# A change to a kernel

A Trainium2 kernel in raw Bass. Each change is traced through the code before it is run; then its result is given, and at the end why.

## The inputs

From the reference program:

~~~python
D_MODEL = 2048
BATCH = 1
SEQ = 256
DEPTH = 2
MIX_WIDTH = D_MODEL
A_HEAD_DIM = 64
A_WIDTH = 3 * D_MODEL // 8
A_Q_HEADS = A_WIDTH // A_HEAD_DIM
A_KV_HEADS = A_Q_HEADS // 3
A_GROUP = A_Q_HEADS // A_KV_HEADS
A_KV_WIDTH = A_KV_HEADS * A_HEAD_DIM
WINDOW = 128
ATTN_BLOCK = 128
ROPE_THETA = 500000.0
ROT_DIM = A_HEAD_DIM // 4
B_WIDTH = D_MODEL // 4
B_CONV_WIDTH = 31
C_HEAD_DIM = 128
C_HEADS = (MIX_WIDTH - A_WIDTH - B_WIDTH) // C_HEAD_DIM
C_WIDTH = C_HEADS * C_HEAD_DIM
C_CONV_WIDTH = 4
CHUNK = 64
EPS = 1e-6
MAX_POS_OFFSET = 4096
COL_SPLITS = (A_WIDTH, A_KV_WIDTH, A_KV_WIDTH, A_WIDTH,
              2 * B_WIDTH, B_WIDTH,
              3 * C_WIDTH, C_HEADS, C_HEADS, C_WIDTH)
IN_COLS = sum(COL_SPLITS)
EXPAND = 2
D_INNER = EXPAND * D_MODEL
PLE_DIM = 256
N_MIXERS = 2
POOL_WINDOWS = (2, 4, 8, 16)
N_POOL_GROUPS = len(POOL_WINDOWS)
POOL_GROUP_DIM = D_INNER // N_POOL_GROUPS
LRU_HEADS = 16
LRU_BLOCK = D_INNER // LRU_HEADS
CONV_WIDTH = 4
def setup_inputs(seed=0):
    out = dict(first_inputs(seed))
    for name, value in second_inputs(seed + 1).items():
        if name != "x":
            out[name + "_2"] = value
    return out
def setup_inputs(seed=0):
    import zlib
    import numpy as np
    out = dict(_drawn_inputs(seed))
    spreads = {}
    factors = {'norm_w': 2.894,
     'q_norm_w': 8.0,
     'k_norm_w': 8.0,
     'sinks': 18.051,
     'b_conv_b': 5.075,
     'b_ln_w': 8.0,
     'b_ln_b': 8.0,
     'b_pw_b': 6.482,
     'c_onorm_w': 5.056,
     'conv_b_2': 26.952,
     'lru_ba_2': 194.001,
     'lru_bx_2': 64.0,
     'g_ple_in_2': 32.84,
     'g_pre_2': 6.934,
     'g_post_2': 8.0,
     'pool_b_2': 8.0,
     'pool_scale_2': 8.0,
     'lru_wa_2': 4.732,
     'g_ple_out_2': 8.0}
    for name, (base, spread) in spreads.items():
        noise = np.random.default_rng([zlib.crc32(name.encode()), seed]).standard_normal(out[name].shape)
        drawn = base * np.exp(spread * noise) if base else spread * noise
        out[name] = __import__('jax').numpy.asarray(drawn.astype(out[name].dtype))
    for name, factor in factors.items():
        out[name] = (out[name] * factor).astype(out[name].dtype)
    return out
~~~

## The kernel

This version passes the check below. Parts that the changes do not touch are left out, as marked.

~~~python
import numpy as np
import concourse.bass as bass
from concourse import mybir
from contextlib import ExitStack
F32 = mybir.dt.float32
F32R = mybir.dt.float32r
I32 = mybir.dt.int32
ALU = mybir.AluOpType
ACT = mybir.ActivationFunctionType
AX = mybir.AxisListType
# ... lines 11 to 17 stand in the diff
        "chunk", "half", "norm_p", "dn_p", "cf_p", "at_p",
        "hi", "ev_a", "norm_a", "dn_a", "cf_a", "at_a", "y_a", "u_a", "step_a", "post_a",
        "lo", "ev_v", "norm_v", "dn_v", "cf_v", "at_v", "y_v", "x_v", "uc_v", "d_v", "z_v", "step_v", "post_v")
def plan():
    ch = []
    def cols(name, l, c0, n, nkt=16, step=4):
        for k in range(0, nkt, step):
            ch.append((name, l, k, min(step, nkt - k), c0, n))
    for l in range(2):
        for c in (2048, 2560):
            cols("w_in", l, c, 512, step=2 if l == 0 and c == 2048 else 4)
        cols("w_vba", l, 0, 268)
        for c in (3584, 4096, 4608, 5120):
            cols("w_in", l, c, 512)
        cols("w_in", l, 5632, 256, step=8)
        cols("w_in", l, 5900, 512)
        cols("w_in", l, 6412, 256, step=8)
        for c in (3072, 0, 512):
            cols("w_in", l, c, 512)
        cols("w_in", l, 1280, 512)
        cols("b_pw_w", l, 0, 512, nkt=4)
        cols("w_in", l, 1792, 256, step=8)
# ... lines 40 to 42 left out
        for part, gs in ((early, (0, 1)), (soon, (0, 1)), (early + soon, (2,)), (soon + late, (3,))):
            for g in gs:
                for k, n in part:
                    ch.append(("w_out", l, k, n, 512 * g, 512))
    def u(l, g, i):
        cols("w_in_2", l, 1024 * g + 512 * i, 512)
    def z(l, g, i):
        cols("w_in_2", l, 4096 + 1024 * g + 512 * i, 512)
    def o(l, g):
        for i in range(4):
            for k in (0, 4):
                ch.append(("w_out_2", l, 8 * g + k, 4, 512 * i, 512))
    def pool(g):
        for i in range(2):
            for k in (0, 4):
                ch.append(("pool_w_2", g, k, 4, 512 * i, 512))
    def gates(n):
        ch.append(("lru_w", 0, 8 * n, 8, 0, 256))
    def post(l):
        for g in range(2):
            ch.append(("w_ple_2", l, 0, 2, 1024 * g, 1024))
        for g in range(4):
            cols("w_ple_gate_2", l, 512 * g, 512)
    u(0, 0, 0), u(0, 0, 1)
    for g in range(4):
        z(0, g, 0), z(0, g, 1)
        if g > 0:
            o(0, g - 1)
# ... lines 71 to 77 stand in the diff
        if n < 7:
            z(1, n // 2, n % 2)
            u(1, (n + 1) // 2, (n + 1) % 2)
        if n in (2, 4):
            o(1, n // 2 - 1)
        gates(n)
# ... lines 84 to 86 left out
    for k in (0, 4):
        for i in range(4):
            ch.append(("w_out_2", 1, 24 + k, 4, 512 * i, 512))
    post(1)
    return ch
def const_columns():
# ... lines 93 to 111 left out
    for g, w in enumerate((2, 4, 8, 16)):
# ... lines 113 to 115 left out
CHAN = ["norm_w", "b_conv_w", "b_conv_b", "b_ln_w", "b_ln_b", "b_pw_b", "c_conv_w", "c_onorm_w", "g_pre_2",
        "pool_b_2", "pool_scale_2", "conv_w_2", "conv_b_2", "lru_ba_2", "lru_bx_2", "lru_L_2", "g_ple_in_2"]
ROW = ["q_norm_w", "k_norm_w", "sinks", "c_a_log", "c_dt_bias"]
SHAPE = {"norm_w": (2, 2048), "b_conv_w": (2, 31, 512), "b_conv_b": (2, 512), "b_ln_w": (2, 512), "b_ln_b": (2, 512),
# ... lines 120 to 123 left out
def table_order():
    first = ["eps", "norm_w", "ones", "ident", "invf", "b_conv_w", "b_conv_b", "c_conv_w", "c_a_log", "c_dt_bias"]
# ... lines 126 to 133 left out
class Signals:
    def __init__(self, nc, ctx):
        self.sem = {n: ctx.enter_context(nc.semaphore("s_" + n)) for n in SEMS}
        self.count = {}
        self.at = {}
        self.bank = {}
# ... lines 140 to 146 left out
    def to(self, name, *key):
        return self.sem[name], self.at[name, key] if self.final else 1
# ... lines 149 to 159 left out
    def wait_ge(self, sem, value):
        if self.seen.get(id(sem), 0) < value:
            self.seen[id(sem)] = value
            self.e.wait_ge(sem, value)
def rest(n):
    for _ in range(n):
        yield
# ... lines 167 to 181 left out
def program(nc, wall, tab, pos_d, pT_d, xin, xT_d, gpost_d, gplo_d, xsave, out):
    chunks = plan()
    NCH = len(chunks)
    AT, NT = column_table()
    split_at = [c for c in range(NCH) if chunks[c][0] in SPLIT]
    split_no = {c: s for s, c in enumerate(split_at)}
# ... lines 188 to 193 stand in the diff
        W = ctx.enter_context(nc.sbuf_tensor("W", [128, NRAW, SLOT], F32))
        WL = nc.alloc_sbuf_tensor_at("WL", [128, NRAW, SLOT], F32R, offset=nc.sbuf_base - 4 * NRAW * SLOT)
        WH = ctx.enter_context(nc.sbuf_tensor("WH", [128, NSPL, SLOT], F32R))
# ... lines 197 to 202 stand in the diff
        def over(name, off, shape, dt=F32):
            return nc.alloc_sbuf_tensor_at(name, shape, dt, offset=q_at + 4 * off)
        X = over("X", 10240, [128, 2, 2048])
        Y = over("Y", 0, [128, 16, 256])
        X0 = over("X0", 0, [128, 16, 256])
        SQ0 = over("SQ0", 4096, [128, 16, 256])
        O = over("O", 0, [128, 2, 2048])
# ... lines 210 to 215 left out
        PS = ctx.enter_context(nc.psum_tensor("PS", [128, 4096], F32))
        K = Signals(nc, ctx)
        up, to = K.up, K.to
        def tb(name, off=0, n=1):
            return TB[:, AT[name] + off:AT[name] + off + n]
        def tbl(name, n=128):
            return TB[:, AT[name]:AT[name] + n]
        def row(name, l):
            w = SHAPE[name][1]
            return TB[:, AT[name] + l * w:AT[name] + (l + 1) * w]
        def sc(off, n):
            assert off + n <= NQ - 4096, (off, n)
            return Q[:, 4096 + off:4096 + off + n]
        def quad(ap):
            return ap.rearrange("p (u c) -> p u c", u=4)
        def pair(ap):
# ... lines 232 to 238 stand in the diff
                return PS[:, 2048 * (g % 2) + 512 * b:2048 * (g % 2) + 512 * b + 512]
            if g in LAST_G:
                return PS[:, 1024 * (g % 4) + 512 * b:1024 * (g % 4) + 512 * b + 512]
            return PS[:, 1024 * (g % 2) + 512 * b:1024 * (g % 2) + 512 * b + 512]
        def sums(g, b, k):
            v = PS[:, 2048 * (g % 2) + 1024 * b:2048 * (g % 2) + 1024 * b + 1024]
            return v.rearrange("p (i k t) -> p i k t", i=2, k=2)[:, :, k, :]
        def sbank(*key):
            i = K.bank.get(key, 0)
            return PS[:, 2048 + 512 * i:2560 + 512 * i]
        ident, ones = tbl("ident"), tbl("ones")
        NH, NM = AT["ones"] + 128, AT["c_dt_bias"] + 12
# ... lines 251 to 261 left out
        UU, TT_, XX = sc(0, 1536), sc(1536, 1536), sc(3072, 1536)
        TC, UC, XC = TT_[:, 0:768], TT_[:, 768:1536], XX[:, 0:768]
# ... lines 264 to 275 left out
        PTH = nc.alloc_sbuf_tensor_at("PTH", [128, 2, 256], F32R, offset=q_at - 4 * 512)
        ZT = Q[:, 8192:10240].rearrange("p (i c) -> p i c", i=8)
        PU, PA, PB = (Q[:, 18432 + 1088 * k:19520 + 1088 * k].rearrange("p (i c) -> p i c", i=4) for k in range(3))
        RAWL = Q[:, 14336:15372].rearrange("p (i c) -> p i c", i=4)
        UCS = (Q[:, 15372:16396], Q[:, 20512:21536])
# ... lines 281 to 286 stand in the diff
        ng = SM[:, 672:704]
        LEVELS = (4, 8, 16, 32, 64, 128)
        def rb(n):
            return RBT[:, :].unsqueeze(1).to_broadcast([128, n, 256])
        def hl_of(n, kt):
# ... lines 292 to 299 left out
        for c, ch in enumerate(chunks):
            count[ch[0], ch[1]] = c
        za_end = {}
        for c, (name, l, k0, nk, c0, n) in enumerate(chunks):
            if name == "w_in" and c0 == 1792:
                za_end[l] = c
        out_end = [count["w_out", l] for l in range(2)]
        lru_end = max(c for c, ch in enumerate(chunks) if ch[0] == "w_in_2" and ch[1] == 1)
        pool_end = max(c for c, ch in enumerate(chunks) if ch[0] == "w_in_2" and ch[1] == 0)
        gate_end = [count["w_ple_gate_2", l] for l in range(2)]
        ple_end = count["w_ple_2", 0]
        SOON = (0, 4, 6, 10, 14)
        free_h = {}
        for c, (name, l, k0, nk, c0, n) in enumerate(chunks):
            if name == "w_out" and c0 == 1536:
                free_h[l + 1, k0] = c
        H_END = {1: out_end[0], 2: out_end[1], 3: pool_end, 4: gate_end[0], 5: lru_end}
        def sync(e, w):
# ... lines 318 to 320 left out
            for c, (name, l, k0, nk, c0, n) in enumerate(chunks):
# ... lines 322 to 326 left out
                if c >= NRAW:
                    w.wait_ge(*to("chunk", c - NRAW))
                m = nk * n
                e.dma_start(W[:, c % NRAW, 0:m], wall[off:off + 128 * m].rearrange("(p f) -> p f", p=128)).then_inc(
                    *up(f"w{c % NRAW}", c, by=16))
# ... lines 332 to 341 left out
        def tensor(e, w):
# ... lines 343 to 345 left out
            def mm(o, l, r, start=True, stop=True):
                return e.matmul(o, l, r, start=start, stop=stop, skip_group_check=True)
            def side(key, *free):
# ... lines 349 to 353 left out
                K.bank[key] = i
                return PS[:, 2048 + 512 * i:2560 + 512 * i]
            def released(g):
                before = (g - 3, g - 2) if g in (POOL_G[1], LRU_G[1]) else (g - 2,)
                if g in range(LAST_G.start, LAST_G.stop + 2):
                    before = ((LRU_G[-2], LRU_G[-2], LRU_G[-1], LRU_G[-1]) + tuple(LAST_G))[g - LAST_G.start:][:1]
# ... lines 360 to 363 left out
                if g in (POOL_G[0], LRU_G[0]):
# ... lines 365 to 367 left out
            class Group:
                def __init__(self, src, ready, ncols, mode, nk):
# ... lines 370 to 372 left out
                    self.bank = [bank(self.g, b) for b in range(4 if mode == "wide" else 2)]
                def feed(self, kts=None, col=0, half=None):
                    c = here["c"]
                    name, l, k0, nk, c0, n = chunks[c]
                    if c in split_no:
                        s = split_no[c] % NSPL
                        hi, lo = (v[:, i, 0:nk * n].rearrange("p (k n) -> p k n", k=nk)
                                  for v, i in ((WH, s), (WL, c % NRAW)))
                        w.wait_ge(*to("lo", c))
                    else:
                        raw = W[:, c % NRAW, 0:nk * n].rearrange("p (k n) -> p k n", k=nk)
                        w.wait_ge(*to(f"w{c % NRAW}", c))
                    if self.done == 0:
                        released(self.g)
                    kts = range(k0, k0 + nk) if kts is None else kts
                    for kl, kt in enumerate(kts):
# ... lines 389 to 391 left out
                        x = x if isinstance(x, tuple) else (x[:, 0], x[:, 1], x) if c in split_no else x
                        if c not in split_no:
                            passes = ((raw, x),)
                        elif self.mode == "wide":
                            passes = ((lo, x[0]), (hi, x[2].rearrange("p k t -> p (k t)")))
                        else:
                            passes = ((lo, x[0]), (hi, x[1]), (hi, x[0]))
                        for n_p, (wt, s) in enumerate(passes):
                            first = self.done == 0 and n_p == 0
                            last = self.done == self.nk - 1 and n_p == len(passes) - 1
# ... lines 402 to 415 left out
                            if end and half is None:
                                i.then_inc(*up("chunk", c))
# ... lines 418 to 424 left out
                def halves(self, l):
                    c = here["c"]
                    name, _, k0, nk, c0, n = chunks[c]
                    hi, lo = (v[:, i, 0:nk * n].rearrange("p (k n) -> p k n", k=nk)
                              for v, i in ((WH, split_no[c] % NSPL), (WL, c % NRAW)))
                    w.wait_ge(*to("lo", c))
                    for j in range(2):
# ... lines 432 to 436 left out
                        i.then_inc(*(up("chunk", c) if j else up("half", "t0", l)))
# ... lines 438 to 480 left out
            def opening(n, *steps, mode="cm"):
                def factors():
# ... lines 483 to 485 left out
                    mm(b[:, 0:256], ones, SM[:, 704:960]).then_inc(*up("norm_p", n, "rb"))
# ... lines 487 to 494 left out
            def decays(l):
# ... lines 496 to 499 left out
                mm(b[:, 16:28], ones, gs[:, 12:24], start=False).then_inc(*up("dn_p", l, "gc"))
# ... lines 501 to 507 left out
            def delta_net(l):
# ... lines 509 to 511 left out
                for k in range(6):
                    b = side(("dn", l, "ss", k), ("dn_a", l, "ln", k))
                    mm(b, ones, sq[:, 512 * k:512 * k + 512]).then_inc(*up("dn_p", l, "ss", k))
# ... lines 515 to 533 left out
                lo, hi = slice(0, 64), slice(64, 128)
# ... lines 535 to 682 left out
                for k in range(3):
                    b = side(("dn", l, "on", k), ("dn_a", l, "on", k))
                    mm(b, ones, DI[:, 512 * k:512 * k + 512]).then_inc(*up("dn_p", l, "on", k))
# ... lines 686 to 699 left out
            def attention(l):
# ... lines 701 to 748 left out
                for n in range(3):
                    b = side(("at", l, "av", n), ("at_v", l, "av", n))
                    for j in range(2):
                        for q in range(2):
                            h = 4 * n + 2 * j + q
                            o = b[64 * q:64 * q + 64, 256 * j:256 * j + 256]
                            vs = slice(64 * (h // 3), 64 * (h // 3) + 64)
                            mm(o[:, 0:128], av[:, 0, vs], s3[:, h, 0:128], start=(j == 0))
                            mm(o[:, 128:256], av[:, 0, vs], s3[:, h, 128:256], start=False, stop=False)
                            i = mm(o[:, 128:256], av[:, 1, vs], s3[:, h, 256:384], start=False)
# ... lines 759 to 809 left out
            def out_part(l, g, halves=1):
                if l == 0:
                    def ready(kt):
                        return [("y_v", "pool", g, (kt - 8 * g) // 4)]
                else:
                    def ready(kt):
                        n = 2 * g + (kt - 8 * g) // 4
                        return [("y_v", "lru", n, (kt % 4) // 2 if n == 7 else 0)]
                for hf in range(halves):
                    for i in range(4):
                        Group(lambda kt: YS[:, kt - 8 * g], ready, 512, "tm",
                              8 // halves).all()
            def pool_layer():
                assert here["g"] + 1 == POOL_G[0]
# ... lines 824 to 830 left out
                for g in range(4):
                    proj(2, 512, "wide")
                    proj(2, 512, "wide")
                    if g > 0:
                        out_part(0, g - 1)
                    for i in range(2):
                        Group(lambda kt: D[:, kt], lambda kt: [("d_v", g, kt // 4)], 512, "wide",
# ... lines 838 to 861 stand in the diff
                            i.then_inc(*up("chunk", c))
                    here["c"] += 1
                    for _ in range(4):
                        pump()
                assert here["g"] + 1 == LRU_G[0]
# ... lines 867 to 869 left out
                for n in range(8):
# ... lines 871 to 873 left out
                    if n in (2, 4):
                        out_part(1, n // 2 - 1)
                    gates(n)
                    if n == 6:
                        out_part(1, 2)
                proj(4, 512, "wide")
                out_part(1, 3, halves=2)
            def post(l, n):
# ... lines 882 to 892 left out
                g.halves(l)
# ... lines 894 to 900 left out
        def scalar(e, w):
# ... lines 902 to 904 left out
            def act(o, a, f, *sig, lag=0, **k):
                if len(past) > lag:
                    w.wait_ge(*past[-1 - lag])
                sig = sig or ("step_a",)
                e.activation(o, a, f, **k).then_inc(*up(*sig))
                past.append((K.sem[sig[0]], K.count[sig[0]]))
            def lnexp():
                e.preload_act_table_set(LNEXP)
            def high(c):
                if c >= NCH or c not in split_no:
                    return
                s, m = split_no[c], chunks[c][3] * chunks[c][5]
                w.wait_ge(*to(f"w{c % NRAW}", c))
                if s >= NSPL:
                    w.wait_ge(*to("chunk", split_at[s - NSPL]))
                e.activation(WH[:, s % NSPL, 0:m], W[:, c % NRAW, 0:m], ACT.Copy).then_inc(*up("hi", c))
            def tick(again=False):
                if not again:
                    high(here["c"] + NSPL - 1)
# ... lines 924 to 926 left out
            def group(n):
# ... lines 928 to 930 left out
                w.wait_ge(*to("chunk", here["c"] - 1))
# ... lines 932 to 941 left out
            def rstd(sid, o):
                w.wait_ge(*to("norm_v", "sum", sid))
                act(o, SM[:, 8:10], ACT.Ln, scale=1.0 / 2048, bias=tb("eps"))
                act(o, o, ACT.Exp, "norm_a", "rstd", sid, scale=-0.5, bias=0.0)
            def first_sums(dst, g, *ready):
                for r in ready:
                    w.wait_ge(*to(*r))
                for b in range(2):
                    act(dst(b), sums(g, b, 0), ACT.Copy, *(("ev_a", g) if b else ()), lag=b)
# ... lines 951 to 955 left out
            gain = {0: AT["norm_w"], 1: AT["norm_w"] + 16, 2: AT["g_pre_2"], 3: AT["g_ple_in_2"],
                    4: AT["g_pre_2"] + 16, 5: AT["g_ple_in_2"] + 16}
            def turned(n, k, dst, *name):
                w.wait_ge(*to("norm_p", n, k))
                for j in range(2):
                    act(dst[:, k + j, :], sbank("norm", n, k)[:, 256 * j:256 * j + 256], ACT.Copy,
                        "norm_a", n, *name, k + j, scale=TB[:, gain[n] + k + j:gain[n] + k + j + 1], lag=j)
            def upper(n, i):
                if n:
                    w.wait_ge(*to("chunk", H_END[n]))
                for k in (4 * i, 4 * i + 2):
                    turned(n, k, HH, "hh")
            def entry(n):
                def upper_of(k, after):
                    w.wait_ge(*to("chunk", free_h[n, after]))
# ... lines 971 to 1030 left out
            def delta_net(l):
# ... lines 1032 to 1036 left out
                for k in range(6):
                    w.wait_ge(*to("dn_p", l, "ss", k))
                    act(rn[:, 512 * k:512 * k + 512], sbank("dn", l, "ss", k), ACT.Ln, "dn_a", l, "ln", k,
                        scale=1.0, bias=tb("eps"), lag=min(k, 3))
# ... lines 1041 to 1089 left out
                for k in range(3):
                    w.wait_ge(*to("dn_p", l, "on", k))
                    act(KD[:, 512 * k:512 * k + 512], sbank("dn", l, "on", k), ACT.Ln, "dn_a", l, "on", k,
                        scale=1.0 / 128, bias=tb("eps"), lag=k)
                act(KD, KD, ACT.Exp, "dn_a", l, "onr", scale=-0.5, bias=0.0)
            def conformer(l, g):
# ... lines 1096 to 1100 left out
                for m in range(4):
                    wk = TB[:, AT["b_conv_w"] + 124 * l + 120 + m:AT["b_conv_w"] + 124 * l + 121 + m]
                    act(ACC[:, m, :], HB[:, m, 30:286], ACT.Identity, *(("cf_a", l, "acc") if m == 3 else ()),
                        scale=wk, bias=tb("b_conv_b", 4 * l + m), lag=m)
# ... lines 1105 to 1114 left out
                for m in range(4):
                    act(ACC[:, m, :], ACC[:, m, :], ACT.Silu, *(("cf_a", l, "silu") if m == 3 else ()),
                        scale=tb("b_ln_w", 4 * l + m), bias=tb("b_ln_b", 4 * l + m), lag=m)
# ... lines 1118 to 1169 left out
            def block1(l):
# ... lines 1171 to 1177 left out
                else:
                    for i in range(8):
# ... lines 1180 to 1184 left out
                        for k in (2 * i, 2 * i + 1):
                            act(HH[:, k, :], X0[:, k, :], ACT.Copy, "norm_a", 0, "hh", k,
                                scale=TB[:, gain[0] + k:gain[0] + k + 1])
# ... lines 1188 to 1204 left out
                for t in range(2):
                    act(AV[:, 256 * t:256 * t + 256], bank(g, t)[:, 0:256], ACT.Copy, *(("ev_a", g) if t else ()),
                        scale=SM[:, 10 + t:11 + t], lag=t)
# ... lines 1208 to 1218 left out
                for i in range(2):
                    g = group(4)
                    for t in range(2):
                        act(qv[:, t, 512 * i:512 * i + 512], bank(g, t), ACT.Copy, *(("ev_a", g) if t else ()),
                            scale=SM[:, 10 + t:11 + t], lag=t)
# ... lines 1224 to 1227 left out
                for k in (10, 12):
                    w.wait_ge(*to("dn_v", l, "y"))
                    act(YC[:, k - 10:k - 8, 0, :], Y[:, k:k + 2, :], ACT.Copy, "y_a", l, k, lag=k // 2 - 5)
                skip(1)
                group(2)
                def ysplit(k, lag, *ready):
                    w.wait_ge(*to(*ready))
                    act(HH[:, k:k + 2, :], Y[:, k:k + 2, :], ACT.Copy, "y_a", l, k, lag=lag)
# ... lines 1236 to 1250 left out
            def out_part(l, g, halves=1):
                for hf in range(halves):
                    for i in range(4):
                        if g == 3 and hf == halves - 1:
                            if i == 0:
                                finish(here["last"])
                                w.wait_ge(*(to("y_v", "lru", 7, 1) if l else to("y_v", "pool", 3, 1)))
                            load_gain(l, i)
                        gi = group(2 // halves)
                        if g == 0:
                            for t in range(2):
                                act(O[:, t, 512 * i:512 * i + 512], bank(gi, t), ACT.Copy,
                                    *(("ev_a", gi) if t else ()), lag=t)
                        if g == 3 and hf == halves - 1:
                            sumsq(3 + 4 * l, i, JUNK, O, ("ev_v", gi))
            def load_pt(l):
                e.dma_start(Q[:, 21760:22272], pT_d[:, 512 * l:512 * l + 512]).then_inc(*up("pT", l, by=16))
            def upper_pt(l):
                w.wait_ge(*to("pT", l))
                act(PTH[:, :, :], PT, ACT.Copy, "u_a", "pT", l)
            def load_gain(l, i):
                cs = slice(512 * i, 512 * i + 512)
                e.dma_start(GP[:, cs], gpost_d[l:l + 1, cs].to_broadcast([128, 512])).then_inc(
                    *up(f"gpost{i}", l, by=16))
            def load_last_gain(l):
                e.dma_start(GL, gplo_d[l:l + 1, :].to_broadcast([128, 2048])).then_inc(*up("gple", l, by=16))
            def pool_layer():
                def windows(g, i):
# ... lines 1279 to 1281 left out
                    if g:
                        w.wait_ge(*to("chunk", mix_end[g - 1]))
                    src = (PA, PB)[g % 2]
                    act(DH[:, 4 * i:4 * i + 4, :], src[:, :, 16:272], ACT.Copy, "u_a", "d", g, i)
# ... lines 1286 to 1305 left out
                for g in range(4):
                    if g == 1:
                        upper_pt(0)
                    for i in range(2):
# ... lines 1310 to 1312 left out
                        here["gate"] = begin(gate(ZT[:, 4 * i:4 * i + 4, :], gi, "u_a", "z", g, i))
                    if g > 0:
                        out_part(0, g - 1)
                        oend = here["c"] - 1
                    finish(here["win"])
                    for i in range(2):
# ... lines 1319 to 1321 left out
                        w.wait_ge(*to("ev_v", gi))
                        if g:
                            w.wait_ge(*to("chunk", oend))
                        act(YH[:, 4 * i:4 * i + 4, :], ZT[:, 4 * i:4 * i + 4, :], ACT.Copy, "y_a", "pool", g, i)
                    mix_end[g] = here["c"] - 1
# ... lines 1327 to 1333 stand in the diff
                        w.wait_ge(*to("y_v", "lru", n - 2, 0))
                    for k, (dst, bias) in enumerate(((LRU[n % 2][0], "lru_ba_2"), (LRU[n % 2][1], "lru_bx_2"))):
                        if k:
                            w.wait_ge(*to("chunk", gate_chunk[n]))
                        else:
                            w.wait_ge(*to("half", "gate", n))
                        for j in range(4):
                            act(dst[:, 256 * j:256 * j + 256],
                                bank(gi, 2 * k + j // 2)[:, 256 * (j % 2):256 * (j % 2) + 256], ACT.Sigmoid,
                                *((("ev_a", gi) if k else ("u_a", "r", n)) if j == 3 else ()),
                                bias=tb(bias, 4 * n + j), scale=1.0, lag=min(4 * k + j, 3))
                def chain(n):
                    parts = 2 if n == 7 else 1
                    m = 4 // parts
# ... lines 1348 to 1357 stand in the diff
                        w.wait_ge(*to("step_v", "ta", n, k))
                        act(TA[:, c_], TA[:, c_], ACT.Sqrt, "step_a", "rt", n, k)
                    yield from rest(26 if n == 6 else 20 if n == 7 else 9)
                    for k in range(parts):
                        j0 = 4 * (n % 2) + m * k
                        w.wait_ge(*to("z_v", n, k))
                        if n > 1 and k == 0 and n // 2 > 0:
                            w.wait_ge(*to("chunk", o_end[n // 2 - 1]))
                        act(YH[:, j0:j0 + m, :], ZT[:, j0:j0 + m, :], ACT.Copy, "y_a", "lru", n, k)
# ... lines 1367 to 1377 left out
                rstd(6, SM[:, 10:12])
                w.wait_ge(*to("step_v", "ng"))
                e_ = SM[:, 960:992]
                act(e_, ng, ACT.Abs)
                act(e_, e_, ACT.Exp, "step_a", "c8", scale=-1.0, bias=0.0)
# ... lines 1383 to 1389 stand in the diff
                        w.wait_ge(*to("step_v", "ig", n - 2))
                    for m in range(4):
                        i = 4 * n + m
# ... lines 1393 to 1398 stand in the diff
                        gi = group(4)
                        first_sums(lambda b: RAWL[:, 2 * b:2 * b + 2, 3:259], gi, ("uc_v", n - 1))
                    else:
                        gi = skip(2)
                    begin(first_tap(n, gi))
                load_u(0)
                ch = None
                def load_z(n):
# ... lines 1407 to 1409 left out
                    return begin(gate(ZT[:, 4 * (n % 2):4 * (n % 2) + 4, :], gi, "u_a", "lz", n))
                for n in range(8):
                    if n == 1:
                        upper_pt(1)
                    if n < 7:
                        load_z(n)
                        load_u(n + 1)
                        if ch:
                            finish(ch)
                    if n in (2, 4):
                        out_part(1, n // 2 - 1)
                        o_end[n // 2 - 1] = here["c"] - 1
                    tick()
                    gate_chunk[n] = here["c"] - 1
                    here["g"] += 1
                    evict_gates(n, here["g"] - 1)
                    if n == 7:
                        finish(ch)
                    ch = begin(chain(n))
                    if n == 6:
                        out_part(1, 2)
                        o_end[2] = here["c"] - 1
                load_z(7)
                here["last"] = ch
                out_part(1, 3, halves=2)
            def post(l, n):
                rstd(3 + 4 * l, SM[:, 12:14])
                for i in range(4):
# ... lines 1438 to 1442 left out
                    else:
                        w.wait_ge(*to("chunk", here["c"] - 1))
                    if i == 0:
                        w.wait_ge(*(to("y_v", "pool", 3, 1) if l == 0 else to("y_v", "lru", 7, 1)))
                    for t in range(2):
                        act(E[:, t, 512 * i:512 * i + 512], bank(gi, t), ACT.Copy, *(("ev_a", gi) if t else ()),
# ... lines 1449 to 1461 left out
                def sigmoid(i, t, gi):
                    cs = slice(512 * i, 512 * i + 512)
                    act(O[:, t, cs], bank(gi, t), ACT.Sigmoid, *(("ev_a", gi) if t else ("post_a", "sg", l, i)),
                        scale=SM[:, 10 + t:11 + t], bias=0.0)
# ... lines 1466 to 1480 left out
                w.wait_ge(*to("chunk", here["c"] - 1))
# ... lines 1482 to 1492 left out
        def vector(e, w):
# ... lines 1494 to 1499 left out
            def after(sig):
                sig = sig or ("step_v",)
                s = up(*sig)
                past.append((s[0], K.count[sig[0]]))
                return s
            def tt(o, a, b, op, *sig, lag=0):
                before(lag)
                e.tensor_tensor(o, a, b, op).then_inc(*after(sig))
# ... lines 1508 to 1510 left out
            def ts(o, a, s1, s2, op0, op1, *sig, lag=0):
                before(lag)
                if s2 is None:
                    e.tensor_scalar(o, a, s1, None, op0).then_inc(*after(sig))
                else:
                    e.tensor_scalar(o, a, s1, s2, op0, op1).then_inc(*after(sig))
# ... lines 1517 to 1528 left out
            def low(c):
# ... lines 1530 to 1532 left out
                w.wait_ge(*to("hi", c))
                e.tensor_tensor(WL[:, c % NRAW, 0:m], W[:, c % NRAW, 0:m], WH[:, s % NSPL, 0:m].bitcast(F32),
                                ALU.subtract).then_inc(*up("lo", c))
# ... lines 1536 to 1541 left out
            def group(n):
# ... lines 1543 to 1545 left out
                w.wait_ge(*to("chunk", here["c"] - 1))
                return here["g"] - 1
            def group_ahead(n):
                for _ in range(n - 1):
                    tick()
                w.wait_ge(*to("chunk", here["c"]))
# ... lines 1552 to 1592 left out
            def first_opening():
# ... lines 1594 to 1600 left out
                w.wait_ge(*to("chunk", here["c"] - 1))
                return here["g"] - 1
            def opening(n, sid):
# ... lines 1604 to 1620 left out
                w.wait_ge(*to("chunk", here["c"] - 1))
# ... lines 1622 to 1812 left out
            def attention(l):
# ... lines 1814 to 1846 left out
                parts = ((0, 128), (128, 384))
# ... lines 1848 to 1903 left out
            def block1(l):
# ... lines 1905 to 1945 left out
                for m in range(4):
                    stt(Y[:, 6 + m, :], bank(g, m // 2)[:, 256 * (m % 2):256 * (m % 2) + 256],
# ... lines 1948 to 1950 left out
                def add_x(i, g):
                    w.wait_ge(*to("back", l))
                    for t in range(2):
                        v = X[:, t, 512 * i:512 * i + 512]
                        tt(v, v, bank(g, t), ALU.add, *(("ev_v", g) if t else ()), lag=t)
# ... lines 1956 to 1968 left out
            def lower_pt(l):
                w.wait_ge(*to("u_a", "pT", l))
                tt(PTL[:, :, :], PT, PTH[:, :, :].bitcast(F32), ALU.subtract, "d_v", "pT", l)
            def out_part(l, g, halves=1):
                for hf in range(halves):
                    if halves == 2 and hf:
                        finish(here["last"])
                    for i in range(4):
                        final = g == 3 and hf == halves - 1
                        if final:
                            gi = group_ahead(2 // halves)
                        else:
                            gi = group(2 // halves)
                        cs = slice(512 * i, 512 * i + 512)
                        if g:
                            for t in range(2):
                                tt(O[:, t, cs], O[:, t, cs], bank(gi, t), ALU.add, *(("ev_v", gi) if t else ()), lag=t)
                        if final and i < 3:
                            low(here["c"] + NSPL - 2)
                        if final and i == 3:
                            total(3 + 4 * l)
                        if final:
                            w.wait_ge(*to("norm_a", "ss", 3 + 4 * l, i, 1))
                            w.wait_ge(*to(f"gpost{i}", l))
                            for t in range(2):
                                tt(O[:, t, cs], O[:, t, cs], GP[:, cs], ALU.mult, lag=1)
            def pool_layer():
                def windows(g, i):
# ... lines 1997 to 2006 left out
                    ts(other[:, :, 16:272], src[:, :, 16:272], 1.0 / k, None, ALU.mult, None)
                    yield
                    tt(other[:, :, 16:32], src[:, :, 16:32], tbl(f"cnt{g}", 16).unsqueeze(1).to_broadcast([128, 4, 16]),
                       ALU.mult)
                    tt(src[:, :, 16:272], other[:, :, 16:272], PU[:, :, 16:272], ALU.subtract, "d_v", "src", g, i)
                    yield
                    w.wait_ge(*to("u_a", "d", g, i))
                    tt(DL[:, 4 * i:4 * i + 4, :], src[:, :, 16:272], DH[:, 4 * i:4 * i + 4, :].bitcast(F32),
                       ALU.subtract, "d_v", g, i)
                    yield
                def scales(g, i):
                    yield from rest(4)
                    w.wait_ge(*to("u_a", "z", g, i))
                    for j in range(4 * i, 4 * i + 4):
                        ts(ZT[:, j, :], ZT[:, j, :], tb("pool_scale_2", 8 * g + j), None, ALU.mult, None, lag=j % 4)
# ... lines 2022 to 2035 left out
                for g in range(4):
# ... lines 2037 to 2041 left out
                    if g > 0:
                        out_part(0, g - 1)
                    finish(here["win"])
                    for i in range(2):
                        gi = group(2)
                        finish(here["z"])
                        for j in range(4):
                            n = 4 * i + j
                            w.wait_ge(*to("ev_a", gi))
                            stt(MIX[:, j, :], bank(gi, j)[:, 256:512], tb("pool_b_2", 8 * g + n), MIX[:, j, :],
                                ALU.add, ALU.add, lag=j)
                        tt(ZT[:, 4 * i:4 * i + 4, :], MIX, ZT[:, 4 * i:4 * i + 4, :], ALU.mult, "ev_v", gi)
                        w.wait_ge(*to("y_a", "pool", g, i))
                        tt(YL[:, 4 * i:4 * i + 4, :], ZT[:, 4 * i:4 * i + 4, :],
# ... lines 2056 to 2075 stand in the diff
                    m = 4 // parts
# ... lines 2077 to 2089 stand in the diff
                        stt(TA[:, c_], SQ2[:, c_], 1.0, TA[:, c_], ALU.add, ALU.mult)
                        ts(TA[:, c_], TA[:, c_], 0.0, None, ALU.max, None, "step_v", "ta", n, k)
                    yield from rest(16 if n == 6 else 12 if n == 7 else 5)
                    j0 = 4 * (n % 2)
                    for k, c_ in enumerate(cut):
                        w.wait_ge(*to("step_a", "rt", n, k))
                        tt(IG[:, c_], IG[:, c_], TA[:, c_], ALU.mult)
                        for j in range(m * k, m * (k + 1)):
                            js = slice(256 * j, 256 * j + 256)
                            before(j - m * k)
                            e.tensor_tensor_scan(TA[:, js], R[:, js], IG[:, js], 0.0, ALU.mult, ALU.add).then_inc(
                                *after(()))
                    yield from rest(6 if n == 7 else 0)
                    w.wait_ge(*to("u_a", "lz", n))
                    for k, c_ in enumerate(cut):
                        zv = ZT[:, j0 + m * k:j0 + m * (k + 1), :]
                        tt(zv, zv, v3(TA[:, c_]), ALU.mult, "z_v", n, k)
                    yield from rest(8 if n < 6 else 13 if n == 6 else 2)
                    for k in range(parts):
                        js = slice(j0 + m * k, j0 + m * (k + 1))
                        w.wait_ge(*to("y_a", "lru", n, k))
                        tt(YL[:, js, :], ZT[:, js, :], YH[:, js, :].bitcast(F32), ALU.subtract, "y_v", "lru", n, k)
                    yield
# ... lines 2113 to 2119 stand in the diff
                cv = begin(conv(0))
                begin(decay_rates())
                ch = None
                for n in range(8):
                    if n == 1:
                        lower_pt(1)
                    if n < 7:
# ... lines 2127 to 2130 left out
                        if ch:
                            finish(ch)
                    if n in (2, 4):
                        out_part(1, n // 2 - 1)
                    tick()
                    here["g"] += 1
                    if n == 7:
                        finish(ch)
                    ch = begin(chain(n, here["g"] - 1))
                    if n == 6:
                        out_part(1, 2)
                summed(lambda b: ZT[:, 4 + 2 * b:6 + 2 * b, :], group(4))
                here["last"] = ch
                out_part(1, 3, halves=2)
            def post(l, n):
                w.wait_ge(*to("norm_a", "rstd", 3 + 4 * l))
                for i in range(4):
                    cs = slice(512 * i, 512 * i + 512)
# ... lines 2149 to 2154 left out
                for i in range(3):
                    lower(n, i)
                    low(here["c"] + NSPL - 2)
# ... lines 2158 to 2196 left out
                for i in range(4):
                    cs = slice(512 * i, 512 * i + 512)
# ... lines 2199 to 2206 left out
            for i in range(NSPL - 1):
# ... lines 2208 to 2219 left out
        block = ctx.enter_context(nc.Block())
# ... lines 2221 to 2232 left out
def kernel(**inputs):
# ... lines 2234 to 2240 left out
    ch = plan()
# ... lines 2242 to 2244 left out
    for name, l, k0, nk, c0, n in ch:
# ... lines 2246 to 2274 left out
~~~

## The check

Each version is built for the chip and then run in the instruction-level simulator with its race detector on. The run must end, and the outputs must be finite and agree with the reference within bounds. A version can fail by a data race, a semaphore race, a deadlock, NaN or inf, wrong values, a read of memory that it has not written, or a refusal by the build. The simulator fills memory that was never written with NaN and refuses most reads of bytes that still belong to an earlier tile.

## Change 1, to the kernel above

~~~diff
--- before.py
+++ after.py
@@ -11,7 +11,7 @@
 T = 256
 NRAW = 5
 NSPL = 4
-SPLIT = ("w_in", "w_vba", "w_out", "w_in_2", "w_out_2", "w_ple_gate_2", "w_ple_2", "pool_w_2")
+SPLIT = ("w_in", "w_vba", "w_out", "w_in_2", "w_out_2", "w_ple_gate_2", "w_ple_2", "pool_w_2", "lru_w")
 SLOT = 2048
 LNEXP = "natural_log_exp_and_others"
 SEMS = ("head", "near", "tab", "pos", "xt0", "xt1", "xt2", "xt3", "xt4", "xt5", "xt6", "xt7", "w0", "w1", "w2", "w3", "w4", "saved", "back", "gpost0", "gpost1", "gpost2", "gpost3", "gple", "pT", "out",
@@ -71,7 +71,9 @@
         pool(g)
         if g < 3:
             u(0, g + 1, 0), u(0, g + 1, 1)
-    o(0, 3)
+    for k in (0, 4):
+        for i in range(4):
+            ch.append(("w_out_2", 0, 24 + k, 4, 512 * i, 512))
     post(0)
     u(1, 0, 0)
     for n in range(8):
@@ -188,6 +190,7 @@
     ctx = ExitStack()
     with ctx:
         TB = ctx.enter_context(nc.sbuf_tensor("TB", [128, NT], F32))
+        tb_at = nc.sbuf_base - 4 * NT
         SM = ctx.enter_context(nc.sbuf_tensor("SM", [128, 1056], F32))
         POSI = ctx.enter_context(nc.sbuf_tensor("POSI", [128, 8], I32))
         RBT = ctx.enter_context(nc.sbuf_tensor("RBT", [128, 256], F32))
@@ -197,6 +200,7 @@
         H = ctx.enter_context(nc.sbuf_tensor("H", [128, 16, 2, 256], F32R))
         HH, HL = (H[:, :, k, :] for k in range(2))
         QA = ctx.enter_context(nc.sbuf_tensor("QA", [128, 3584], F32))
+        qa_at = nc.sbuf_base - 4 * 3584
         NQ = 22320
         Q = ctx.enter_context(nc.sbuf_tensor("Q", [128, NQ], F32))
         q_at = nc.sbuf_base - 4 * NQ
@@ -232,7 +236,7 @@
             return ap.rearrange("p (a c) -> p a c", a=2)
         def three(ap):
             return ap[:, 0:384].rearrange("p (h c) -> p h c", h=3)
-        POOL_G, LRU_G = range(41, 80), range(89, 124)
+        POOL_G, LRU_G = range(41, 84), range(93, 128)
         LAST_G = range(LRU_G.stop, LRU_G.stop + 8)
         def bank(g, b):
             if g in POOL_G or g in LRU_G:
@@ -281,6 +285,10 @@
         ucs = [v.rearrange("p (i c) -> p i c", i=4) for v in UCS]
         LRU = (tuple(Q[:, 16396 + 1024 * k:17420 + 1024 * k] for k in range(3)),
                tuple(QA[:, 1024 * k:1024 * k + 1024] for k in range(3)))
+        u_at = tb_at + 4 * (-(-AT["b_conv_w"] // 8) * 8)
+        UH = nc.alloc_sbuf_tensor_at("UH", [128, 4, 256], F32R, offset=u_at)
+        UL = (nc.alloc_sbuf_tensor_at("UL0", [128, 2, 256], F32R, offset=u_at + 4 * 1024),
+              nc.alloc_sbuf_tensor_at("UL1", [128, 2, 256], F32R, offset=qa_at + 4 * 3072))
         MIX = QA[:, 0:1024].rearrange("p (j t) -> p j t", j=4)
         SQ2 = Q[:, 19468:20492]
         c8 = SM[:, 640:672]
@@ -838,24 +846,26 @@
                               8).all()
                     if g < 3:
                         load_u(g + 1)
-                out_part(0, 3)
+                out_part(0, 3, halves=2)
             def lru_layer():
                 def gates(n):
                     c = here["c"]
-                    ucv = ucs[n % 2]
-                    w.wait_ge(*to(f"w{c % NRAW}", c))
-                    w.wait_ge(*to("uc_v", n))
+                    hi, lo = (v[:, i, :].rearrange("p (k n) -> p k n", k=8)
+                              for v, i in ((WH, split_no[c] % NSPL), (WL, c % NRAW)))
+                    w.wait_ge(*to("lo", c))
+                    w.wait_ge(*to("uc_v", "lo", n))
                     g = here["g"]
                     here["g"] += 1
                     released(g)
                     for k0 in (0, 4):
-                        wt = W[:, c % NRAW, :].rearrange("p (k n) -> p k n", k=8)[:, k0:k0 + 4, :]
                         for kl in range(2):
                             for h in range(2):
-                                for j in range(2):
-                                    i = mm(bank(g, k0 // 2 + h)[:, 256 * j:256 * j + 256],
-                                           wt[:, 2 * h + kl, 128 * j:128 * j + 128], ucv[:, 2 * h + kl, :],
-                                           start=(kl == 0 and j == 0), stop=(kl == 1))
+                                uh, ul = UH[:, 2 * h + kl, :], UL[h][:, kl, :]
+                                for n_p, (wt, s) in enumerate(((lo, uh), (hi, ul), (hi, uh))):
+                                    for j in range(2):
+                                        i = mm(bank(g, k0 // 2 + h)[:, 256 * j:256 * j + 256],
+                                               wt[:, k0 + 2 * h + kl, 128 * j:128 * j + 128], s,
+                                               start=(kl == 0 and n_p == 0 and j == 0), stop=(kl == 1 and n_p == 2))
                         if k0 == 0:
                             i.then_inc(*up("half", "gate", n))
                         else:
@@ -1327,7 +1337,7 @@
                     if g < 3:
                         load_u(g + 1)
                 here["last"] = None
-                out_part(0, 3)
+                out_part(0, 3, halves=2)
             def lru_layer():
                 def evict_gates(n, gi):
                     if n > 1:
@@ -1348,10 +1358,14 @@
                     cut = [slice(256 * m * k, 256 * m * (k + 1)) for k in range(parts)]
                     R, IG, TA = LRU[n % 2]
                     yield from rest(1 if n < 7 else 0)
+                    if n == 0:
+                        w.wait_ge(*to("step_v", "c8"))
                     for k, c_ in enumerate(cut):
-                        w.wait_ge(*to("step_v", "la", n, k))
-                        act(TA[:, c_], R[:, c_], ACT.Tanh, scale=-1.0, bias=0.0)
-                        act(R[:, c_], R[:, c_], ACT.Exp, scale=1.0, bias=0.0)
+                        tiles = [(slice(256 * j, 256 * j + 256), 4 * n + j) for j in range(m * k, m * k + m)]
+                        for js, i in tiles:
+                            act(TA[:, js], R[:, js], ACT.Tanh, scale=ng[:, i:i + 1], bias=0.0, lag=min(i % m, 3))
+                        for js, i in tiles:
+                            act(R[:, js], R[:, js], ACT.Exp, scale=c8[:, i:i + 1], bias=0.0, lag=m - 1)
                         act(SQ2[:, c_], R[:, c_], ACT.Square, "step_a", "sq", n, k)
                     yield from rest(6 if n < 7 else 4)
                     for k, c_ in enumerate(cut):
@@ -1383,7 +1397,7 @@
                 gate_chunk, o_end = {}, {}
                 wo = AT["conv_w_2"] + 96
                 def first_tap(n, gi):
-                    yield from rest(9)
+                    yield from rest(6)
                     w.wait_ge(*to("ev_v", gi))
                     if n > 1:
                         w.wait_ge(*to("chunk", gate_chunk[n - 2]))
@@ -1393,6 +1407,11 @@
                         act(ucs[n % 2][:, m, :], RAWL[:, m, 3:259], ACT.Identity,
                             *(("u_a", "uc", n) if m == 3 else ()), scale=TB[:, wo + i:wo + i + 1],
                             bias=tb("conv_b_2", i), lag=m)
+                    yield from rest(45 if n in (3, 5) else 13)
+                    w.wait_ge(*to("uc_v", n))
+                    if n:
+                        w.wait_ge(*to("chunk", gate_chunk[n - 1]))
+                    act(UH[:, :, :], ucs[n % 2], ACT.Copy, "u_a", "uh", n)
                     yield
                 def load_u(n):
                     if n:
@@ -2056,20 +2075,26 @@
                            YH[:, 4 * i:4 * i + 4, :].bitcast(F32), ALU.subtract, "y_v", "pool", g, i)
                     if g < 3:
                         load_u(g + 1)
-                out_part(0, 3)
+                here["last"] = None
+                out_part(0, 3, halves=2)
             def lru_layer():
                 wo = AT["conv_w_2"]
                 def conv(n):
                     ucv = ucs[n % 2]
-                    yield from rest(10)
+                    yield from rest(6)
                     w.wait_ge(*to("u_a", "uc", n))
                     for k in range(3):
-                        yield from rest(4)
+                        yield from rest(3)
                         for m in range(4):
                             i = 4 * n + m
                             wk = TB[:, wo + 32 * k + i:wo + 32 * k + i + 1]
                             stt(ucv[:, m, :], RAWL[:, m, k:k + 256], wk, ucv[:, m, :], ALU.mult, ALU.add,
                                 *(("uc_v", n) if k == 2 and m == 3 else ()), lag=3 if k else m)
+                    yield from rest(39 if n in (3, 5) else 7)
+                    w.wait_ge(*to("u_a", "uh", n))
+                    for h in range(2):
+                        tt(UL[h][:, :, :], ucv[:, 2 * h:2 * h + 2, :], UH[:, 2 * h:2 * h + 2, :].bitcast(F32),
+                           ALU.subtract, *(("uc_v", "lo", n) if h else ()), lag=h)
                 def chain(n, gi):
                     R, IG, TA = LRU[n % 2]
                     parts = 2 if n == 7 else 1
@@ -2077,13 +2102,8 @@
                     cut = [slice(256 * m * k, 256 * m * (k + 1)) for k in range(parts)]
                     UC = UCS[n % 2]
                     v3 = lambda ap: ap.rearrange("p (i c) -> p i c", i=m)
-                    w.wait_ge(*to("u_a", "r", n))
-                    for k, c_ in enumerate(cut):
-                        i = 4 * n + m * k
-                        tt(v3(R[:, c_]), v3(R[:, c_]), c8[:, i:i + m].unsqueeze(2).to_broadcast([128, m, 256]), ALU.mult,
-                           "step_v", "la", n, k, lag=k)
                     w.wait_ge(*to("ev_a", gi))
-                    tt(IG, IG, UC, ALU.mult, "step_v", "ig", n, lag=parts)
+                    tt(IG, IG, UC, ALU.mult, "step_v", "ig", n, lag=1)
                     yield from rest(5 if n < 7 else 4)
                     for k, c_ in enumerate(cut):
                         w.wait_ge(*to("step_a", "sq", n, k))
@@ -2113,7 +2133,8 @@
                 def decay_rates():
                     yield from rest(23)
                     yield from softplus(c8, ng, SM[:, 960:1056], 32, "step_a", "c8")
-                    ts(c8, c8, -8.0, None, ALU.mult, None)
+                    ts(ng, c8, 8.0, None, ALU.mult, None)
+                    ts(c8, c8, -8.0, None, ALU.mult, None, "step_v", "c8")
                 ts(ng, TB[:, AT["lru_L_2"]:AT["lru_L_2"] + 32], -1.0, None, ALU.mult, None, "step_v", "ng")
                 zero(RAWL[:, :, 0:3])
                 scaled(lambda b: RAWL[:, 2 * b:2 * b + 2, 3:259], opening(4, 6))
~~~

### Trace

1. The hunks.
   - `SPLIT` gains `lru_w`, so `split_no`, WH slots, `hi` and `lo` signals cover the gate chunks.
   - `plan()` emits the last pool `w_out_2` chunks k-major.
   - `tb_at` and `qa_at` record bases. `UH`, `UL0` (over TB) and `UL1` (over QA) are new F32R names.
   - `POOL_G` and `LRU_G` shift.
   - Tensor, scalar and vector call `out_part(0, 3, halves=2)`. Tensor `gates` runs three F32R passes.
   - Scalar `chain` takes its scales from `ng` and `c8`, and the `la` wait goes. `first_tap` gains the `UH` copy.
   - Vector `conv` gains the `UL` subtraction, `chain` loses the `la` product, and `decay_rates` writes `ng` and signals `step_v c8`.

2. Splitting `lru_w`. A chunk is `("lru_w", 0, 8 * n, 8, 0, 256)`, so m = 8·256 = 2048 = `SLOT`. It fits WH and WL whole. `high(c)` waits `w{c}` and the chunk four splits earlier. `low(c)` waits `hi` before overwriting W with WL. `sync` refills the slot only after `chunk` c-5. The tensor engine swaps its raw wait for `w.wait_ge(*to("lo", c))`, which stands behind both. Does the closer reuse block? `high(here["c"] + 3)` waits for chunk `here["c"] - 1`, which precedes the chunk being ticked. That does not need the later eviction.

3. Pool tail order. Chunks now run k=24 with i=0..3, then k=28 with i=0..3. With halves=2 each group has nk = 8//2 = 4 and takes one chunk. Tiles 24..27 wait `y_v pool 3 0` and tiles 28..31 wait `y_v pool 3 1`, because `(kt - 8 * g) // 4` gives 0 then 1. Vector adds both halves into O with `if g:`. Only `hf == 1` does the gain and sum of squares. Scalar calls `group(1)` eight times, one per chunk. Vector calls `group(1)` four times and then `group_ahead(1)` four times. All match.

4. Group numbers. Four groups became eight, so four more are used: range(41,80) to range(41,84), and LRU from 89 to 93. Its length is 124-89 = 35 before and 128-93 = 35 after. The shift of 4 keeps g%2 and g%4, so every later bank expression is unchanged. `LAST_G` follows from `LRU_G.stop`. Closed.

5. `here["last"]` in vector. `if halves == 2 and hf: finish(here["last"])` now runs in the pool layer, so the name must exist. The diff adds `here["last"] = None`. Scalar already called `finish(None)` for the pool tail. The body of `finish` is left out.

6. Gate matmuls. For each k0 and h the bank is k0//2+h: 0, 1, then 2, 3. The first matmul in a bank is kl=0, n_p=0, j=0 with start=True. By the Trainium skill's PSUM page it clears the bits of the whole bank, so j=1 without start overwrites its own columns. The other ten matmuls in that bank add. Does j=0 get cleared again? Only one start per bank occurs, since the condition includes `n_p == 0 and j == 0`. The last pair has stop=True for both j. Passes are lo·uh, hi·ul and hi·uh, the right split product. The weight index `k0 + 2 * h + kl` equals the old slice's index. Both operands are F32R, [128,128] and [128,256], and the output is half a bank. The `half` signal stays on the last matmul of k0=0.

7. UH lifetime. Scalar writes it after `uc_v n` and, for n>0, after `chunk gate_chunk[n-1]`, so gates(n-1) finished reading. UL is written by vector after `u_a uh n`, thus also after gates(n-1). Tensor waits `uc_v lo n`, which comes on the h=1 subtraction. The h=0 one precedes it in the vector FIFO, and the scalar copy is behind `uh`. For n=0 there is no earlier reader. The lo subtraction uses `lag=h`: h=0 waits for the last conv step, and h=1 need not wait for h=0 since the destinations differ.

8. Is `gate_chunk[n-1]` set when read? From `load_u(3)` follow eight out_part chunks and gates(2), so nine ticks. The copy sits 6+45 = 51 steps in. With four pumps a tick, as the tensor side shows, that is tick 13, after gates(2). For n=1 the copy is at 6+13 = 19, about tick 5, after gates(0) at tick 1. For n=7, gates(6) is again the first tick. Scalar's pump count is left out. The vector conv total is 6+9+7 = 22 steps, equal to the old 10+12.

9. Could engines block each other there? Vector waits `uh n` at step 22 (54 for n=3, 5), and scalar issues it at 19 (51). Scalar waits only for `uc_v n` at vector step 15 and an earlier gate chunk. Vector's `low` runs ahead of the consumed chunk, so scalar reaches its copy.

10. UH and UL bytes. UH takes 1024 words and UL0 takes 512 from `b_conv_w` up. Below stand `ones`, `ident` and `eps`, which stay. At the start lie `b_conv_w` (248 columns) and other first-model tables, dead since both block1 layers precede pool. What fills the rest of the 1536 columns is set in left-out lines of `table_order`. UL1 is QA[3072:3584], beyond `LRU[1]`, which ends at 3072. UCS[1], SQ2 and PT are in Q. No printed overlap appears.

11. `ng` and `c8`. Formerly la = -8·sp·r, TA = tanh(-la), R = exp(la). Now ng = 8·sp and c8 = -8·sp, so `Tanh(ng·R)` and `Exp(c8·R)` give the same. `ts(ng, c8, 8.0)` comes before c8 is scaled in place. Scalar's read of old `ng` is behind `step_a c8`. Scalar waits `step_v c8` at n=0, and its queue covers later n. The old chain(0) used c8 in its first vector step, so that signal was already issued by then.

12. Lags. The Trainium skill warns that engine order alone does not make a same-engine read-after-write safe on these engines. The first Tanh has lag 0 and waits for the last sigmoid. Lags 1..3 reach no further than just before that tile's group. The first Exp has lag m-1 = 3, so past[-4] is the Tanh of the same tile. With m=2 and lag 1 it is past[-2], also the same tile. Square has lag 0 and waits for all Exps.

13. Waits lost with `la`. SQ2 is one buffer: what orders Square(n) after the vector read for n-1? Scalar chain(n-1) waited `step_v ta n-1`, issued after that read, and finishes before chain(n). TA of n-2 is closed by scalar's wait on `z_v n-2`. R of n-2 is closed by `y_v lru n-2`. The vector scan reads R behind `rt`, after Exp. `IG` with lag=1 reads UC behind `ev_a gi`, which follows gates(n) and `uc_v lo n`. UCS reuse still waits `step_v ig n-2`.

14. Weighing. No printed line shows a fault. The riskiest new access is the single UH buffer rewritten each n, closed by `w.wait_ge(*to("chunk", gate_chunk[n - 1]))`. What remains open is the table order under UH and UL0, and the pump pacing. A pass is forecast.

Verdict before the run: it passes the check (chance of passing: 77 in 100).

### Result

The version read memory that it had not written, or went out of bounds.

~~~text
RuntimeError: Attempt to read data for sbuf tensor PTH_60 (id: 26) accessed memory that's potentially conflicting with
  - UL1_63 (line 291, 
~~~

## Trying a fix

The message, cut after `UL1_63 (line 291, `, says that a read of `PTH` met bytes that `UL1` also claims. `QA` is 3584 words and `Q` follows it, so `q_at - 4 * 512` is `qa_at + 4 * 3072`: `PTH` and `UL1` are the same 512 words. Step 10 compared `UL1` with `LRU[1]` only. `upper_pt(1)` fills `PTH` at n == 1 for the post layer, while `conv(n)` rewrites `UL1` for every n up to 7. The line that places `UL1` set this off. It needs 512 words free from the subtraction of `conv(n)` to `gates(n)`. The `TA` third of `LRU[n % 2]` is idle then: `chain(n - 2)` is finished, and `Tanh` of n comes after the gate chunk. Moving the `PTH` split instead would rest on left-out lines.

~~~diff
--- before.py
+++ after.py
@@ -288,6 +288,8 @@
         u_at = tb_at + 4 * (-(-AT["b_conv_w"] // 8) * 8)
         UH = nc.alloc_sbuf_tensor_at("UH", [128, 4, 256], F32R, offset=u_at)
-        UL = (nc.alloc_sbuf_tensor_at("UL0", [128, 2, 256], F32R, offset=u_at + 4 * 1024),
-              nc.alloc_sbuf_tensor_at("UL1", [128, 2, 256], F32R, offset=qa_at + 4 * 3072))
+        UL0 = nc.alloc_sbuf_tensor_at("UL0", [128, 2, 256], F32R, offset=u_at + 4 * 1024)
+        UL1 = nc.alloc_sbuf_tensor_at("UL1", [128, 2, 256], F32R, offset=q_at + 4 * 18448)
+        UL2 = nc.alloc_sbuf_tensor_at("UL2", [128, 2, 256], F32R, offset=qa_at + 4 * 2048)
+        UL = ((UL0, UL1), (UL0, UL2))
         MIX = QA[:, 0:1024].rearrange("p (j t) -> p j t", j=4)
         SQ2 = Q[:, 19468:20492]
@@ -861,5 +863,5 @@
                         for kl in range(2):
                             for h in range(2):
-                                uh, ul = UH[:, 2 * h + kl, :], UL[h][:, kl, :]
+                                uh, ul = UH[:, 2 * h + kl, :], UL[n % 2][h][:, kl, :]
                                 for n_p, (wt, s) in enumerate(((lo, uh), (hi, ul), (hi, uh))):
                                     for j in range(2):
@@ -2094,5 +2096,5 @@
                     w.wait_ge(*to("u_a", "uh", n))
                     for h in range(2):
-                        tt(UL[h][:, :, :], ucv[:, 2 * h:2 * h + 2, :], UH[:, 2 * h:2 * h + 2, :].bitcast(F32),
+                        tt(UL[n % 2][h][:, :, :], ucv[:, 2 * h:2 * h + 2, :], UH[:, 2 * h:2 * h + 2, :].bitcast(F32),
                            ALU.subtract, *(("uc_v", "lo", n) if h else ()), lag=h)
                 def chain(n, gi):
~~~

`UL1` is now Q[18448:18960], inside Q[18444:19468], and `UL2` is QA[2048:2560], so neither meets `PTH`. Before the write, the vector engine has finished `chain(n - 2)`; after the reads, scalar waits for `gate_chunk[n]` ahead of `Tanh`. No space is added. The new risk is a left-out buffer of the post layer or the opening over these words at n = 0 or 1. The table order under `UH` and `UL0` also stays open. A pass is more likely than not. Chance of passing: 70 in 100.

The patched version passed the check.

The pass confirms that moving the low half off the bytes of `PTH` removes the fault, and the patch cures it with every product of the change kept. No space is added and the waits are untouched. Disjointness from left-out buffers at n = 0 and 1 rests on the simulator's run; the patched version was not run on a chip. `UL1` and `UL2` were only tried together. That `chain(n - 2)` is finished before the write rests partly on left-out lines, the body of `finish` and the pump pacing.

## Why change 1 failed

The rule comes from the message and the check: most reads of a name's bytes are refused while they still belong to another name. Before the change nothing printed wrote QA's last 512 words in the recurrent layer except `upper_pt`, since `LRU[1]` ends at 3072.

The message as shown does not name the reading instruction. It is likely one of the later `w_ple_2` products, whose lines are left out: vector calls `lower_pt(1)` at the start of n == 1, by the pump pacing before `conv(1)` writes the low half.

A chip would likely be harmed (not run). Scalar reaches `upper_pt(1)` only after `evict_gates(0, ...)` has waited for `gates(0)`, so the `PTH` write does not touch the low half of n = 0. The later writes, however, destroy a `PTH` that layer 1's `w_ple_2` products likely still need.

The trace in hindsight. Step 10 went wrong: "UL1 is QA[3072:3584], beyond `LRU[1]`, which ends at 3072 ... No printed overlap appears." It placed UCS[1], SQ2 and PT in Q but never placed PTH, which is addressed backwards from Q in a printed line. `upper_pt(1)` under `if n == 1:` shows that PTH is in use at the same time.

Step 7 closed the lifetime against gates alone. Its "For n=0 there is no earlier reader" holds for the name UL1, but not for its bytes, which `PTH` also uses. Step 14's "No printed line shows a fault" was false, since the lines that place `PTH`, `QA` and `UL1` are all printed. It then ranked UH as the riskiest access, while the open doubt over UH and UL0 in the table concerned a placement that the patched version keeps unchanged.

To carry over. When a new tensor is placed at a fixed offset inside an existing buffer, turn every other fixed-offset allocation into the same base, including those counted backwards from a neighbouring buffer, and compare byte ranges and lifetimes.
